# A change to a kernel

A Trainium2 kernel in raw Bass. Each change is traced through the code before it is run; then its result is given, and at the end why.

## The inputs

From the reference program:

~~~python
D_MODEL = 1024
BATCH = 1
SEQ = 256
DEPTH = 2
HEAD_DIM = 64
MEM_LEN = 256
MEM_HEADS = 4
MEM_WIDTH = MEM_HEADS * HEAD_DIM
MIX_WIDTH = D_MODEL
CONV_CH = MIX_WIDTH - MEM_WIDTH
CONV_WIDTH = 31
SWA_Q_HEADS = 12
SWA_KV_HEADS = 4
SWA_GROUP = SWA_Q_HEADS // SWA_KV_HEADS
SWA_Q_WIDTH = SWA_Q_HEADS * HEAD_DIM
SWA_KV_WIDTH = SWA_KV_HEADS * HEAD_DIM
WINDOW = 128
BLOCK = 128
D_FF_DENSE = 2816
N_EXPERTS = 8
TOP_K = 2
D_FF_EXPERT = 3584
N_EVEN = (DEPTH + 1) // 2
N_ODD = DEPTH // 2
RMS_EPS = 1e-6
LN_EPS = 1e-5
ALIBI_MAX_BIAS = 8.0
NEG_INF = -1e30
ROT_DIM = HEAD_DIM // 4
ROPE_THETA = 500000.0
DIL_GROUPS = ((128, 1), (512, 4), (2048, 16))
HEADS_PER_DIL_GROUP = 2
N_HEADS_A = len(DIL_GROUPS) * HEADS_PER_DIL_GROUP
N_HEADS_B = 6
N_HEADS_M = 4
MOBA_BLOCK = 256
MOBA_TOPK = 3
MOBA_Q_CHUNK = 32
N_MEM = 256
D_FF = 4 * D_MODEL
N_BRANCH = 3
WIDTH_A = N_HEADS_A * HEAD_DIM
WIDTH_A_OUT = HEADS_PER_DIL_GROUP * HEAD_DIM
WIDTH_B = N_HEADS_B * HEAD_DIM
def setup_inputs(seed=0):
    out = dict(first_inputs(seed))
    for name, value in second_inputs(seed + 1).items():
        if name != "x":
            out[name + "_2"] = value
    return out
def setup_inputs(seed=0):
    import zlib
    import numpy as np
    out = dict(_drawn_inputs(seed))
    spreads = {}
    factors = {'mem_norm_g': 4.192,
     'mem_k_norm_g': 8.0,
     'cv_memq_norm_g': 8.0,
     'sw_q_norm_g': 3.449,
     'sw_k_norm_g': 3.804,
     'sw_memq_norm_g': 8.0,
     'norm_mix_2': 3.961,
     'norm_mem_2': 8.0}
    for name, (base, spread) in spreads.items():
        noise = np.random.default_rng([zlib.crc32(name.encode()), seed]).standard_normal(out[name].shape)
        drawn = base * np.exp(spread * noise) if base else spread * noise
        out[name] = jnp.asarray(drawn.astype(out[name].dtype))
    for name, factor in factors.items():
        out[name] = (out[name] * factor).astype(out[name].dtype)
    return out
~~~

## The kernel

This version passes the check below. Parts that the changes do not touch are left out, as marked.

~~~python
import numpy as np
import concourse.bass as bass
from concourse import mybir
from contextlib import ExitStack
F32, F32R, I32 = mybir.dt.float32, mybir.dt.float32r, mybir.dt.int32
ACT, ALU, AX = mybir.ActivationFunctionType, mybir.AluOpType, mybir.AxisListType
P = 128
T = 2
S = T * P
D = 1024
KD = D // P
HD = 64
# ... lines 13 to 19 left out
NE, FFE = 8, 3584
# ... lines 21 to 23 left out
MAXJOB = 2 * TURN + 2
# ... lines 25 to 32 left out
BIG = 3.0e38
# ... lines 34 to 50 left out
    at, out = 0, {}
# ... lines 52 to 64 left out
    for i, (at, n) in enumerate(plan):
# ... lines 66 to 71 left out
SLOTS_SWA = [(0, 1), (2, 1), (4, 1), (6, 1), (8, 1), (0, 1), (2, 1), (4, 1)]
# ... lines 73 to 76 left out
def pair_stats(stat, i, n):
    lows = stat[:, 96:108] if n > 1 else stat[:, 80 + 4 * (i % 4):84 + 4 * (i % 4)]
    top = stat[:, 108:112] if n > 1 else lows
    c = 112 + 8 * (i % 4)
    return lows, top, stat[:, c:c + 4], stat[:, c + 4:c + 8]
def build(nc, d):
    ctx = ExitStack()
    with ctx:
        cursor = [16512]
        def sb(name, shape, dt, at=None):
            size = int(np.prod(shape[1:])) * 4
            if at is None:
                at = cursor[0]
                cursor[0] += (size + 31) // 32 * 32
            return nc.alloc_sbuf_tensor_at(name, shape, dt, offset=at)
# ... lines 92 to 100 left out
        region = cursor[0]
# ... lines 102 to 110 left out
        z = sb("z", [P, T, QKV2], F32, region)
        gates = sb("gates", [P, T, 3 * D], F32, region + 20480)
        chi = sb("chi", [P, KD, S], F32R, region + 45056)
        clo = sb("clo", [P, KD, S], F32R, region + 53248)
        u = sb("u", [P, FC, PAD + S], F32, region + 20480)
        cacc = sb("cacc", [P, FC, S], F32, region + 20480 + 6912)
        rall = sb("rall", [P, S], F32, region + 22528)
        upr = sb("upr", [P, 2, 512], F32, region + 23552)
        spare = sb("spare", [P, D], F32, region + 40704)
# ... lines 120 to 130 left out
        bias = sb("bias", [P, 12, T, S], F32, region + 20480)
        junk = sb("junk", [P, T, D], F32, pt_at)
        att = sb("att", [P, 2, S], F32, region + 63488)
# ... lines 134 to 136 left out
        morehi = sb("morehi", [P, EXTRA, 1024], F32R, region)
        morelo = sb("morelo", [P, EXTRA, 1024], F32R, region + 8192)
        x2hi = sb("x2hi", [P, KD, S], F32R, hn_at)
        x2lo = sb("x2lo", [P, KD, S], F32R, smx_at)
        diag = [sb(f"diag{k}", [P, TAPS_PE, P], F32, at) for k, at in enumerate(
            (region + 45056, region + 52224, region + 1024, region + 11264, region + 33536, smx_at))]
        small = sb("small", [P, NSM], F32)
        const = sb("const", [P, NCO], F32)
        stat = sb("stat", [P, 160], F32)
        def norm_cols(w, back=0):
            c = 2 * ((w.n["n"] - back) % 4)
            return stat[:, c:c + T]
# ... lines 149 to 157 left out
        jobpos = sb("jobpos", [P, T, MAXJOB], F32, region + 61952)
        jobgate = sb("jobgate", [P, T, MAXJOB], F32, region + 62112)
        jobcur = sb("jobcur", [P, 3, T], F32)
        sel = sb("sel", [P, T, 2 * P], F32R, region + 53248)
        selT = sb("selT", [P, T, P], F32R, region + 55296)
# ... lines 163 to 168 stand in the diff
            return small[:, c + a:c + a + (m if n is None else n)]
        def co(name, a=0, n=None):
            c, m = CO[name]
            return const[:, c + a:c + a + (m if n is None else n)]
        ident = co("ident")
# ... lines 174 to 179 left out
        class Signals:
            def __init__(self, q):
# ... lines 182 to 202 left out
                self.den = sem(q + "den")
                self.inv = sem(q + "inv")
                self.scaled = sem(q + "scaled")
# ... lines 206 to 210 left out
                self.rcopy = sem(q + "rcopy")
                self.pv = sem(q + "pv")
                self.ohi = sem(q + "ohi")
                self.ofree = sem(q + "ofree")
                self.va = sem(q + "va")
                self.vd = sem(q + "vd")
        A, B = Signals("a_"), Signals("b_")
# ... lines 218 to 299 left out
        class Walk:
            def __init__(self, e, s, chain=None):
                self.e, self.s, self.chain = e, s, chain
                self.key = "va" if chain is s.va else "vd"
# ... lines 304 to 312 left out
            def at(self, kind, plus=0):
                v = self.n[kind] + plus
                return v if self.it is None else self.it * self.per[kind] + v
# ... lines 316 to 335 left out
            def link(self, ins):
                self.need(self.mark(ins))
        def output_bank(w, i):
            return L[2 * ((w.n["g"] + 1) % 2) + i % 2]
        def score_bank(w, x):
            s = w.n["s"] + x
            return SC[s % 4] if s % 4 < 2 else L[2 * (w.n["g"] % 2) + s % 4 - 2]
        def lone_bank(w, x):
            return SC[x]
        def lone_output(w, i):
# ... lines 346 to 351 stand in the diff
                return SC[s % 4] if s % 4 < 2 else L[2 * (g % 2) + s % 4 - 2]
            return bank
        def head_bank(i):
            return (SC if i // 2 % 2 else TB)[i % 2]
        WINDOW_HEADS = [(6, "swk"), (0, "swq"), (2, "swq"), (4, "swq"), (8, "swmq")]
# ... lines 357 to 366 left out
        def _(e):
            def panels(s, source, n, first=0, it=None, per=0):
                for i in range(n):
                    p = first + i
                    v = p + 1 if it is None else it * per + (p + 1)
# ... lines 372 to 374 left out
            panels(A, lambda i: d["w1"][i], SLOTS)
            e.dma_start(mbuf[:, :, :], d["mem"].rearrange("(t p) n -> p t n", p=P)).then_inc(s_in[3], 16)
            panels(A, lambda i: d["w1"][SLOTS + i], SLOTS, SLOTS)
            e.dma_start(const[:, MASKS:NCO], d["const"][:, MASKS:NCO]).then_inc(s_masks, 16)
            first = 26
            panels(A, lambda i: d["w1"][2 * SLOTS + i], first - 2 * SLOTS, 2 * SLOTS)
            e.wait_ge(A.tdone, 8)
# ... lines 382 to 384 left out
            with e.Fori(0, turns) as k:
                for i in range(SLOTS):
                    p = first + i
                    e.wait_ge(A.lo, k * SLOTS + (p + 1))
                    e.dma_start(raw[:, p % SLOTS, :], d["w1"][bass.ds(k * SLOTS + p, 1)].rearrange("a p n -> p (a n)")
                                ).then_inc(A.raw[p % SLOTS], 16)
            done = first + turns * SLOTS
            panels(A, lambda i: d["w1"][done + i], PANELS_A - done, done)
            hout = d["out"].rearrange("(t p) n -> p t n", p=P)
            def expert_panel(expert, panel, slot, split):
                e.wait_ge(A.lo, split)
# ... lines 396 to 428 left out
        def _(e):
            e.memset(halfneg[:, :], -0.5).then_inc(s_lnp, 1)
            e.wait_ge(s_lnp, 1)
            def power(ready, v, src, n, done):
                e.wait_ge(ready, v)
                e.tensor_tensor(src, src, halfneg[:, 0:1].to_broadcast([P, n]), ALU.pow).then_inc(done, 1)
# ... lines 435 to 437 left out
            def heads(w, nh, at=32):
                power(w.s.hms, w.at("h", 1), stat[:, at:at + T * nh], T * nh, w.s.hr)
                w.n["h"] += 1
            w = Walk(e, A)
            def diagonals(c):
                for i in range(TAPS_PE):
                    for k in (2 * c, 2 * c + 1):
                        ins = e.tensor_scalar(diag[k][:, i, :], ident, sp("dww", k * TAPS + TAPS_V + i, 1), 1.0, ALU.mult, ALU.mult)
# ... lines 446 to 454 left out
            power(s_ln, 1, stat[:, 8:8 + T], T, s_lnp)
# ... lines 456 to 463 left out
            e.wait_ge(s_masks, 16)
            sloped(0, 3, 1, 4)
            row(w)
            sloped(2, 5, 6)
            heads(w, 8)
# ... lines 469 to 475 stand in the diff
            whose = R[:, 448:592].rearrange("p (a b) -> p a b", b=NE)
            tmp = R[:, 592:736].rearrange("p (a b) -> p a b", b=NE)
            off, total = R[:, 736:754], R[:, 18:20]
            all_jobs = [P, T, MAXJOB, NE]
            both = R[:, 768:1056].rearrange("p (t a b) -> p t a b", t=T, b=NE)
            whose_t = whose.unsqueeze(1).to_broadcast(all_jobs)
            gate = stat[:, 128:144]
# ... lines 483 to 488 left out
            def summed(dst, src):
                for n in (4, 2):
                    step(e.tensor_tensor(src[..., 0:n], src[..., 0:n], src[..., n:2 * n], ALU.add))
                step(e.tensor_tensor(dst, src[..., 0], src[..., 1], ALU.add))
# ... lines 493 to 495 left out
            step(e.tensor_scalar(off, off, float(P), 1000.0, ALU.mult, ALU.add))
            pos_t = pos.rearrange("p (t n) -> p t n", t=T)
            step(e.tensor_tensor(both, whose_t, pos_t.unsqueeze(2).to_broadcast(all_jobs), ALU.mult))
            summed(jobpos[:, :, :], both)
            step(e.tensor_tensor(jobpos[:, :, :], jobpos[:, :, :], off.unsqueeze(1).to_broadcast([P, T, MAXJOB]),
                                 ALU.subtract))
            e.wait_ge(s_ra, 1)
            step(e.tensor_tensor(gate, gate, chosen, ALU.mult))
            step(e.tensor_tensor(both, whose_t, gates_t.unsqueeze(2).to_broadcast(all_jobs), ALU.mult))
            summed(jobgate[:, :, :], both)
            summed(total, gates_t)
            step(e.tensor_tensor(total, total, halfneg[:, 0:1].to_broadcast([P, T]), ALU.pow))
            step(e.tensor_tensor(total, total, total, ALU.mult))
            step(e.tensor_tensor(jobgate[:, :, :], jobgate[:, :, :], total.unsqueeze(2).to_broadcast([P, T, MAXJOB]),
# ... lines 510 to 512 left out
            for l in range(2):
# ... lines 514 to 516 left out
                for n in range(2):
                    e.wait_ge(s_branch, 2 * l + n + 1)
                    e.wait_ge(w.s.free, w.at("g", 2 * n + 3))
                    for t in range(T):
                        y = hn[:, t, n * 512:(n + 1) * 512]
                        i = e.tensor_tensor(y, y, gates[:, t, D + n * 512:D + (n + 1) * 512], ALU.add)
# ... lines 523 to 525 left out
            for t in range(T):
                power(s_var, t + 1, stat[:, 18 + 4 * t:19 + 4 * t], 1, s_r)
        @block.scalar
        def _(e):
            act = nc.scalar.activation
            def split_to(w, target):
                while w.split < target:
# ... lines 533 to 540 left out
                    else:
                        e.wait_ge(loaded[slot], base if w.it is None else w.it * (16 * w.per["p"] // depth) + base)
                    hi, _, before = home(w, p)
                    q = before + SLOTS + 1
                    e.wait_ge(w.s.used, q if w.it is None else w.it * w.per["p"] + q)
# ... lines 546 to 582 left out
            def head_squares(w, parts):
                e.wait_ge(*parts[0])
# ... lines 585 to 603 left out
            def attention(w, pairs, slots, out=output_bank, between=None, parts=False, wide=False):
                plan = score_slots(slots)
                def exps(i, heads=(0, 1)):
                    n, causal, sinks, _ = pairs[i]
                    at = plan[i][0]
                    _, top, den, sunk = pair_stats(stat, i, n)
                    if n > 1:
                        e.wait_ge(w.s.mx, w.turn)
                    for x in heads:
                        if n == 1:
                            e.wait_ge(w.s.sfree, w.at("s", plan[i][2] + x + 1 + 4))
                        for t in range(T):
                            c = score_cols(causal, t)
                            s = score_tile(at + x)[:, t, 0:c] if n == 1 else SMX[:, at + 3 * x:at + 3 * x + 3, t, 0:c]
                            ins = act(s, s, ACT.Exp, bias=top[:, 2 * x + t:2 * x + t + 1], scale=-1.0,
                                      accum_out=den[:, 2 * x + t:2 * x + t + 1])
                        if sinks is not None:
                            ins = act(sunk[:, 2 * x:2 * x + 2], top[:, 2 * x:2 * x + 2], ACT.Exp,
# ... lines 622 to 624 left out
                def copies(i):
# ... lines 626 to 629 left out
                    c = S + P if pairs[i][1] else S
                    act(to[:, c:2 * S], TB[0][:, c:2 * S], ACT.Copy).then_inc(w.s.rcopy, 1)
                    w.n["r"] += 2
                    w.n["v"] += 1
                def pair_out(i):
                    e.wait_ge(w.s.oturn, w.at("o", 1))
                    act(chi[:, pairs[i][3], :], out(w, w.n["o"])[:, S:2 * S], ACT.Copy).then_inc(w.s.ohi, 1)
                    w.n["o"] += 1
                def inverse(i):
                    e.wait_ge(w.s.oturn, w.at("u", 1))
                    e.wait_ge(w.s.ofree, w.at("u", 1))
                    act(att[:, w.n["u"] % 2, :], out(w, w.n["u"])[:, S:2 * S], ACT.Copy).then_inc(w.s.inv, 1)
                    w.n["u"] += 1
                def wide_out(i):
                    e.wait_ge(w.s.scaled, w.at("o", 1))
                    act(chi[:, pairs[i][3], :], att[:, w.n["o"] % 2, :], ACT.Copy).then_inc(w.s.ohi, 1)
                    w.n["o"] += 1
                if wide:
                    return exps, copies, inverse, wide_out
                if parts:
                    return exps, copies, pair_out
                steps = steps_of([x[0] for x in pairs])
                exps(0)
                ahead = 2 if between is None else 1
                if between is None:
                    exps(1)
                else:
                    between(-1)
                for s in range(len(steps) + 2):
                    if s < len(steps):
                        i, j, _ = steps[s]
                        copies(i)
                    if between is not None:
                        between(s)
                    follows = s < len(steps) and j == 0 and i + ahead < len(pairs)
                    if follows:
                        exps(i + ahead, (0,))
                    if s >= 2 and steps[s - 2][2]:
                        pair_out(steps[s - 2][0])
# ... lines 669 to 678 stand in the diff
            act(stat[:, 8:9], u[:, 0, 0:1], ACT.Square)
            e.wait_ge(s_in[2], 16)
            act(junk[:, 0, :], h[:, 0, :], ACT.Square, accum_out=norm_cols(w)[:, 0:1]).then_inc(w.s.nss, 1)
            w.n["n"] += 1
            split_to(w, 1)
# ... lines 684 to 725 left out
            def silus(c):
                e.wait_ge(s_lsc, c + 1)
                for k in (2 * c, 2 * c + 1):
                    act(chi[:, k, :], cacc[:, k, :], ACT.Silu, scale=sp("lng", k, 1), bias=sp("lnb", k, 1))
# ... lines 730 to 739 left out
            attention(w, [(1, False, None, 6 + i) for i in range(2)], SLOTS_MEM, lone_output, between)
# ... lines 741 to 769 left out
                    ).then_inc(w.s.hact, 1)
            chunk(w, 4, last)
            window_squares(0)
            chunk(w, 4, last)
            split_to(w, w.n["p"] + 4)
            window_squares(1)
# ... lines 776 to 784 stand in the diff
            for i in range(10):
                if i < 8:
                    copies(i)
                if i == 0:
                    window_squares(2)
                if i < 6:
# ... lines 791 to 796 stand in the diff
            w.n["s"] += 16
            chunk(w, 4, last)
            turned_early(w, lambda k: sp("swf", k, 1))
            chunk(w, 4, last)
            w.ring = (deep, s_deep, PANELS_A)
            split_to(w, w.n["p"] + 2)
# ... lines 803 to 829 left out
            act(stat[:, 128:144], stat[:, 128:144], ACT.Exp).then_inc(s_ra, 1)
            e.wait_ge(s_tab, 1)
            turns = e.value_load(tab[0:1, 0:1], min_val=1, max_val=2)
            with e.Fori(0, turns) as it:
                w.loop(it, PER_TURN)
                for x in range(TURN):
                    for c in range(FFE // 256):
# ... lines 837 to 843 left out
                        if c == 3:
                            e.wait_ge(w.s.tdone, w.at("t", 1))
                            act(selT[:, :, 0:HD], TB[w.n["t"] % 2][:, 0:S].rearrange("p (t s) -> p t s", t=T)[:, :, 0:HD],
# ... lines 847 to 864 left out
            for l in range(2):
# ... lines 866 to 893 left out
                exps, copies, inverse, pair_out = attention(
# ... lines 895 to 1008 left out
        def _(e):
            v = nc.vector
            def split_to(w, target):
                while w.split < target:
# ... lines 1013 to 1019 left out
                    e.wait_ge(w.s.hi, q if w.it is None else w.it * w.per["p"] + q)
                    hi, lo, _ = home(w, p)
                    v.tensor_tensor(lo, slots[:, slot, :], hi.bitcast(F32), ALU.subtract).then_inc(w.s.lo, 1)
# ... lines 1023 to 1035 left out
            def mean_square(w):
                e.wait_ge(w.s.nss, w.at("n", 1))
                v.tensor_scalar(norm_cols(w), norm_cols(w), 1.0 / D, EPS, ALU.mult, ALU.add).then_inc(w.s.nms, 1)
# ... lines 1039 to 1104 left out
            def attention(w, pairs, slots, out=output_bank, scored=None, between=None, parts=False, bank=None, wide=False):
# ... lines 1106 to 1108 left out
                bank = bank or (lone_bank if parts or wide or scored is not None else score_bank)
                def scores(i, part=None):
                    masks, causal, starts, _, _ = pairs[i]
                    at, user, _ = plan[i]
                    n = len(masks)
                    lows, top, _, _ = pair_stats(stat, i, n)
                    if user is not None:
                        e.wait_ge(w.s.rdone, w.at("r", r0 - w.n["r"] + plan[user][2] + 2 * len(pairs[user][0])))
                    for j in range(n) if part is None else (part,):
                        for x in range(2):
                            e.wait_ge(w.s.sdone, w.at("s", x + 1))
                            tile = score_tile(at + x if n == 1 else at + 3 * x + j)
                            for t in range(T):
                                c = score_cols(causal, t)
                                ins = v.tensor_tensor_reduce(
                                    out=tile[:, t, 0:c], in0=bank(w, x)[:, t * S:t * S + c], in1=masks[j](x, t, c),
                                    op0=ALU.add, op1=ALU.min, scale=-1.0, scalar=starts[x],
# ... lines 1126 to 1132 left out
                if scored is not None:
                    return scores(scored)
                def copies(i):
# ... lines 1136 to 1139 left out
                    c = S + P if pairs[i][1] else S
                    v.tensor_copy(to[:, c:2 * S], TB[1][:, c:2 * S]).then_inc(w.s.rcopy, 1)
                    w.n["r"] += 2
                    w.n["v"] += 1
                def scaled(i):
                    _, _, den, sunk = pair_stats(stat, i, len(pairs[i][0]))
                    e.wait_ge(w.s.ex, w.at("a", i + 1))
                    if pairs[i][3]:
                        w.link(v.tensor_tensor(den, den, sunk, ALU.add))
                    w.link(v.reciprocal(den, den))
                    e.wait_ge(w.s.pv, w.at("v", v0 - w.n["v"] + plan[i][2] // 2 + len(pairs[i][0]) + 2))
                    rows = [P, T, 2, HD]
                    v.tensor_tensor(att[:, w.n["u"] % 2, :].rearrange("p (t x k) -> p t x k", t=T, x=2),
                                    out(w, w.n["u"])[:, 0:S].rearrange("p (t x k) -> p t x k", t=T, x=2),
                                    den.rearrange("p (x t) -> p t x", t=T).unsqueeze(3).to_broadcast(rows), ALU.mult
                                    ).then_inc(w.s.scaled, 1)
                    w.n["u"] += 1
                def pair_out(i):
                    tile = pairs[i][4]
                    e.wait_ge(w.s.ohi, w.at("o", 1))
                    v.tensor_tensor(clo[:, tile, :], out(w, w.n["o"])[:, S:2 * S], chi[:, tile, :].bitcast(F32), ALU.subtract
# ... lines 1161 to 1170 stand in the diff
                    e.wait_ge(w.s.inv, w.at("u", 1))
                    v.tensor_tensor(to, out(w, w.n["u"])[:, 0:S], to, ALU.mult).then_inc(w.s.scaled, 1)
                    w.n["u"] += 1
                def wide_out(i):
                    e.wait_ge(w.s.ohi, w.at("o", 1))
                    tile = pairs[i][4]
                    v.tensor_tensor(clo[:, tile, :], att[:, w.n["o"] % 2, :], chi[:, tile, :].bitcast(F32), ALU.subtract
                                    ).then_inc(w.s.ofree, 1)
                    w.n["o"] += 1
                if wide:
                    return scores, copies, denominators, wide_scaled, wide_out
                if parts:
                    return scores, copies, scaled, pair_out
                steps = steps_of([len(x[0]) for x in pairs])
                if between is None:
                    scores(0)
                    scores(1)
                for s in range(len(steps) + 2):
                    if between is not None:
                        between(s)
                    if s < len(steps):
                        i, j, _ = steps[s]
                        if j == 0 and i + 2 < len(pairs):
                            scores(i + 2)
                        copies(i)
                    if 1 <= s <= len(steps) and steps[s - 1][2]:
                        scaled(steps[s - 1][0])
                    if s >= 2 and steps[s - 2][2]:
                        pair_out(steps[s - 2][0])
                w.n["a"] += len(pairs)
            def plain(x, t, c):
                return zeros[:, 0:1].to_broadcast([P, c])
            def masked(name):
                return lambda x, t, c: mask[name][:, t * S:t * S + c]
            def add_rows(w, banks, n, done):
                for t in range(T):
                    x = h[:, t, n * 512:(n + 1) * 512]
                    i = v.tensor_tensor(x, banks[t][:, :], x, ALU.add)
                w.need(w.mark(i))
                e.sem_inc(w.s.free)
                e.sem_inc(done)
            w = Walk(e, A, A.vd)
            e.drain().then_inc(A.lo, SLOTS)
            e.drain().then_inc(A.free, 2)
# ... lines 1215 to 1220 stand in the diff
            e.wait_ge(s_x1, 16)
            w.link(v.tensor_tensor_reduce(out=junk[:, 1, :], in0=h[:, 1, :], in1=h[:, 1, :], op0=ALU.mult, op1=ALU.add,
                                          scale=1.0, scalar=0.0, accum_out=norm_cols(w)[:, 1:2]))
            mean_square(w)
            split_to(w, 1)
# ... lines 1226 to 1231 left out
            for name in ("cvq", "swq", "swmq"):
                v.tensor_scalar(sp(name), sp(name), HD ** -0.5, None, ALU.mult).then_inc(s_pre, 1)
# ... lines 1234 to 1236 left out
            v.tensor_tensor(rr[:, :, 1, :], router, rr[:, :, 0, :].bitcast(F32), ALU.subtract).then_inc(s_pre, 1)
# ... lines 1238 to 1243 left out
            def taps(n):
                for i in range(w.taps, w.taps + n):
# ... lines 1246 to 1248 left out
                    if tap == 0:
                        ins = v.tensor_scalar(cacc[:, k, :], u[:, k, 0:S], tapw, sp("dwb", k, 1), ALU.mult, ALU.add)
                    else:
                        w.need(marks[f])
                        ins = v.scalar_tensor_tensor(cacc[:, k, :], u[:, k, tap:tap + S], tapw, cacc[:, k, :],
                                                     ALU.mult, ALU.add)
# ... lines 1255 to 1265 left out
            def glu(c, banks):
                e.wait_ge(s_sig, c + 1)
                for f in range(2):
                    i = v.scalar_tensor_tensor(u[:, 2 * c + f, PAD:PAD + S], banks[0][:, f * S:(f + 1) * S],
                                               sp("bglu", 2 * c + f, 1), sg[:, 0, f * S:(f + 1) * S], ALU.add, ALU.mult)
                w.link(i)
                e.sem_inc(A.free)
                e.sem_inc(s_ev)
            def add_taps(c):
                e.wait_ge(s_tap, c + 1)
                w.need(ends[c])
                v.tensor_tensor(cacc[:, 2 * c:2 * c + 2, :], SC[c % 2][:, :].rearrange("p (a s) -> p a s", s=S),
                                cacc[:, 2 * c:2 * c + 2, :], ALU.add).then_inc(s_conv, 1)
# ... lines 1279 to 1288 left out
            e.sem_inc(A.free)
# ... lines 1290 to 1301 left out
            e.sem_inc(A.free)
# ... lines 1303 to 1318 left out
            for c in range(3):
                v.scalar_tensor_tensor(cacc[:, 2 * c:2 * c + 2, :], TB[0][:, 0:S].unsqueeze(1).to_broadcast([P, 2, S]),
                                       -1.0 / CONV, cacc[:, 2 * c:2 * c + 2, :], ALU.mult, ALU.add).then_inc(s_cen, 1)
# ... lines 1322 to 1324 left out
            v.tensor_scalar(stat[:, 8:8 + T], TB[1][:, S:S + T], 1.0 / CONV, LN_EPS, ALU.mult, ALU.add).then_inc(s_ln, 1)
# ... lines 1326 to 1331 left out
            for c in range(3):
                v.tensor_tensor(cacc[:, 2 * c:2 * c + 2, :], cacc[:, 2 * c:2 * c + 2, :],
                                TB[1][:, 0:S].unsqueeze(1).to_broadcast([P, 2, S]), ALU.mult).then_inc(s_lsc, 1)
            def lows(c):
                e.wait_ge(s_lhi, c + 1)
                v.tensor_tensor(clo[:, 2 * c:2 * c + 2, :], cacc[:, 2 * c:2 * c + 2, :],
                                chi[:, 2 * c:2 * c + 2, :].bitcast(F32), ALU.subtract).then_inc(s_llo, 1)
# ... lines 1339 to 1360 left out
            for t in range(T):
                i = v.tensor_scalar(sg[:, 1, t * P:(t + 1) * P], ident, norm_cols(w, 1)[:, t:t + 1], None, ALU.mult)
            i.then_inc(s_dg, 1)
            per_token = rall[:, :].unsqueeze(1).to_broadcast([P, 2, S])
            pair = lambda x: x.rearrange("p (a s) -> p a s", s=S)
            for c in range(FF1 // 256):
                banks = chunk(w, 4, last)
                if c == 0:
                    e.wait_ge(s_rall, 2)
                    w.link(v.tensor_copy(rall[:, :], SC[0][:, 0:S]))
                x, y = sg[:, c % 2, :], upr[:, c % 2, :]
                v.tensor_tensor(pair(x), pair(banks[0][:, :]), per_token, ALU.mult).then_inc(s_gr, 1)
                w.link(v.tensor_tensor(pair(y), pair(banks[1][:, :]), per_token, ALU.mult))
                e.sem_inc(A.free)
                e.wait_ge(s_silu, c + 1)
                w.link(v.tensor_tensor(x, x, y, ALU.mult))
                e.sem_inc(s_act)
                e.wait_ge(s_fhi, c + 1)
                v.tensor_tensor(flo[:, 2 * c:2 * c + 2, :], x.rearrange("p (a s) -> p a s", s=S),
                                fhi[:, 2 * c:2 * c + 2, :].bitcast(F32), ALU.subtract).then_inc(s_frdy, 1)
# ... lines 1381 to 1386 left out
            def scale(c):
                cols, _ = window_block(c)
                head_scale(w, z[:, :, cols[0]:cols[1]], 32 + 16 * c, (8, 8, 4)[c], 2 + c)
            def evicted(c, banks):
# ... lines 1391 to 1394 left out
                w.link(i)
                e.sem_inc(A.free)
# ... lines 1397 to 1407 left out
            scale(0)
            evicted(1, chunk(w, 4, last))
            split_to(w, w.n["p"] + 4)
            head_sums(w, window_block(1)[1], 48, 8)
            split_to(w, w.n["p"] + 5)
# ... lines 1413 to 1421 stand in the diff
            scores(1)
            split_to(w, w.n["p"] + 7)
            window_head(3)
            evicted(2, settled(w, 4))
            for i in range(10):
                if i == 3:
                    window_head(4)
                if i < 6:
                    if i < 4:
                        e.wait_ge(s_bias, (2, 3, 3, 4)[i])
# ... lines 1432 to 1445 stand in the diff
            add_rows(w, chunk(w, 4, last), 1, s_h)
            w.ring = (deep, s_deep, PANELS_A)
            split_to(w, w.n["p"] + 2)
            mean_square(w)
            for q in range(2, 4):
# ... lines 1451 to 1458 left out
            def token_low(t):
                v.scalar_tensor_tensor(toklo[:, t, :], h[:, t, :], norm_cols(w, 1)[:, t:t + 1],
                                       tokhi[:, t, :].bitcast(F32), ALU.mult, ALU.subtract).then_inc(s_tokl, 1)
# ... lines 1462 to 1467 left out
            v.tensor_tensor(stack, co("ident", 0, NE), co("ident", NE, NE), ALU.add)
# ... lines 1469 to 1473 left out
            w.link(v.tensor_tensor(lg, SC[1][:, 0:16].rearrange("p (t n) -> p t n", t=T),
                                   norm_cols(w, 1).unsqueeze(2).to_broadcast([P, T, NE]), ALU.mult))
            pairs = [P, T, NE, NE]
            gt, eq = (R[:, c:c + 128].rearrange("p (t a b) -> p t a b", t=T, b=NE) for c in (64, 192))
            low = co("low").rearrange("p (a b) -> p a b", b=NE)
            other, own = lg.unsqueeze(2).to_broadcast(pairs), lg.unsqueeze(3).to_broadcast(pairs)
            w.link(v.tensor_tensor(gt, other, own, ALU.is_gt))
            w.link(v.tensor_tensor(eq, other, own, ALU.is_equal))
            w.link(v.tensor_tensor(eq, eq, low.unsqueeze(1).to_broadcast(pairs), ALU.mult))
            w.link(v.tensor_tensor(gt, gt, eq, ALU.add))
            w.link(v.reduce_sum(R[:, 24:40].rearrange("p (t n) -> p t n", t=T), gt, axis=AX.X))
# ... lines 1485 to 1489 left out
            w.link(v.scalar_tensor_tensor(jobcur[:, 0, :], L[1][:, 0:16].rearrange("p (t n) -> p t n", t=T)[:, :, 0], 1.0,
                                          chosen.rearrange("p (t n) -> p t n", t=T)[:, :, 0], ALU.add, ALU.mult))
            for t in range(T):
                i = v.tensor_scalar(sel[:, t, P:S], co("iota"), 1.0, jobcur[:, 0, t:t + 1], ALU.add, ALU.is_equal)
# ... lines 1494 to 1502 left out
            wide = [P, MAXJOB, NE]
# ... lines 1504 to 1514 left out
            v.tensor_tensor(gates_t, lg, top.unsqueeze(2).to_broadcast([P, T, NE]), ALU.subtract).then_inc(s_rv, 1)
# ... lines 1516 to 1597 left out
            e.drain().then_inc(B.lo, SLOTS)
            e.drain().then_inc(B.tfree, 2)
            e.drain().then_inc(B.free, 1)
# ... lines 1601 to 1604 left out
            for l in range(2):
                w.layer(l)
                last = 2 * PANELS_B
                if l == 0:
                    gains(0)
                    for q in range(4):
                        split_to(w, min(q + 1, LOOK))
                        turned_group(w, q, lambda k: n2[:, k:k + 1], (x2hi, x2lo))
                        if q < 2:
                            add_scattered(q, turns, 0, (SC, L[2:4])[q])
                            if q == 0:
                                e.drain().then_inc(s_res, 3)
                    e.drain().then_inc(B.free, 1)
                    e.drain().then_inc(B.sfree, 4)
                    e.drain().then_inc(B.ofree, 2)
                    e.drain().then_inc(s_res, 1)
# ... lines 1621 to 1655 left out
                scores, copies, denominators, scaled, pair_out = attention(
# ... lines 1657 to 1774 left out
                for c in range(8):
# ... lines 1776 to 1783 left out
                    for b in range(2):
# ... lines 1785 to 1787 left out
                        v.tensor_tensor(flo[:, k:k + 2, :], sg[:, b, :].rearrange("p (a s) -> p a s", s=S),
                                        fhi[:, k:k + 2, :].bitcast(F32), ALU.subtract).then_inc(s_l2, 1)
# ... lines 1790 to 1812 left out
            for t in range(T):
# ... lines 1814 to 1824 left out
                v.tensor_scalar(mean, mean, 1.0 / D, EPS, ALU.mult, ALU.add).then_inc(s_var, 1)
# ... lines 1826 to 1829 left out
        def _(e):
            mm, tr = nc.tensor.matmul, nc.tensor.transpose
            def chunk_tokens(w, lhi, llo, panels, ntok=T, width=512, k0=0, before=None, pitch=512, at=0):
                e.wait_ge(w.s.free, w.at("g", 1))
                g, k, n = w.n["g"], k0, sum(panels)
                for step, tiles in enumerate(panels):
# ... lines 1836 to 1838 left out
                    phi, plo, _ = home(w, w.n["p"])
# ... lines 1840 to 1850 left out
            def chunk_rows(w, lhi, llo, n, done):
                e.wait_ge(w.s.free, w.at("g", 1))
                g, first = w.n["g"], n - SLOTS
                def panel(step, t):
                    phi, plo, _ = home(w, w.n["p"])
# ... lines 1856 to 1877 left out
            def chunk_features(w, before=None, hi=xhi, lo=xlo):
                e.wait_ge(w.s.free, w.at("g", 1))
                g = w.n["g"]
                for j in range(4):
# ... lines 1882 to 1884 left out
                    phi, plo, _ = home(w, w.n["p"])
# ... lines 1886 to 1946 left out
            def attention(w, pairs, slots, out=output_bank, scored=None, between=None, parts=False, bank=None, wide=False):
                plan = score_slots(slots)
                spare = 2 if bank is not None or not (parts or wide) and scored is None else 4
                bank = bank or (score_bank if spare == 2 else lone_bank)
                def scores(i, part=None):
                    for qp, key, _ in pairs[i][0] if part is None else pairs[i][0][part:part + 1]:
                        e.wait_ge(w.s.sfree, w.at("s", spare))
                        for t in range(T):
                            c = score_cols(pairs[i][1], t)
                            for x in range(2):
                                half = slice(x * HD, (x + 1) * HD)
# ... lines 1958 to 1962 left out
                if scored is not None:
                    return scores(scored)
                if not parts and not wide:
                    e.wait_ge(w.s.free, w.at("g", 2))
                def transposes(i, j):
                    n, at, causal = len(pairs[i][0]), plan[i][0], pairs[i][1]
                    e.wait_ge(w.s.rcopy, w.at("r", 2))
                    for x in range(2):
                        tile = score_tile(at + x if n == 1 else at + 3 * x + j)
                        for kt in range(2):
                            for t in range(kt if causal else 0, T):
                                ins = tr(TB[x][:, kt * S + t * P:kt * S + (t + 1) * P], tile[:, t, kt * P:(kt + 1) * P],
                                         ident)
                        ins.then_inc(w.s.rdone, 1)
                    w.n["r"] += 2
                def values(i, j, later):
                    parts, causal = pairs[i]
                    if j == 0:
                        e.wait_ge(w.s.ofree, w.at("o", 1))
                    e.wait_ge(w.s.rcopy, w.at("r", 2 - 2 * later))
                    blocks = [(t, x, kt) for t in range(T) for x in range(2) for kt in range(t + 1 if causal else T)]
                    for n, (t, x, kt) in enumerate(blocks):
                        at = (2 * t + x) * HD
                        ins = mm(out(w, w.n["o"])[:, at:at + HD], PT[:, w.n["v"] % 2, x, kt * S + t * P:kt * S + (t + 1) * P],
                                 parts[j][2](x, kt), start=(j == 0 and n == 0),
                                 stop=(j == len(parts) - 1 and n == len(blocks) - 1), skip_group_check=True)
                    ins.then_inc(w.s.pv, 1)
                    w.n["v"] += 1
                    if j == len(parts) - 1:
                        w.n["o"] += 1
                def out_turn():
                    e.wait_ge(w.s.scaled, w.at("u", 1))
                    for t in range(T):
# ... lines 1996 to 2007 stand in the diff
                            ins = mm(o[x * HD:(x + 1) * HD, q:S], parts[j][2](x, kt),
                                     PT[:, w.n["v"] % 2, x, kt * S + q:(kt + 1) * S], start=(j == 0 and kt == 0),
                                     stop=(j == len(parts) - 1 and kt == T - 1), skip_group_check=True)
                    ins.then_inc(w.s.pv, 1)
                    w.n["v"] += 1
# ... lines 2013 to 2019 stand in the diff
                    return scores, lambda i: e.wait_ge(w.s.ex, w.at("a", i + 1)), transposes, wide_values
                if parts:
                    return scores, lambda i: e.wait_ge(w.s.ex, w.at("a", i + 1)), transposes, values, out_turn
                if between is None:
                    scores(0)
                    scores(1)
                steps = steps_of([len(x[0]) for x in pairs])
                for s in range(len(steps) + 2):
                    if between is not None:
                        between(s)
                    if s < len(steps):
                        i, j, _ = steps[s]
                        if j == 0:
                            if i + 2 < len(pairs):
                                scores(i + 2)
                            e.wait_ge(w.s.ex, w.at("a", i + 1))
                        transposes(i, j)
                    if 1 <= s <= len(steps):
                        values(*steps[s - 1][0:2], 1 if s < len(steps) else 0)
                    if s >= 2 and steps[s - 2][2]:
                        out_turn()
                w.n["a"] += len(pairs)
                return lambda i: e.wait_ge(w.s.ofree, w.at("o", i + 3 - len(pairs)))
            def mem_pairs(q0):
                return [([(q0 + i, mkT[:, i, :],
                           lambda x, kt, i=i: mkv[:, kt, 256 + (2 * i + x) * HD:256 + (2 * i + x + 1) * HD])], False)
                        for i in range(2)]
            e.drain().then_inc(A.used, SLOTS)
            e.drain().then_inc(A.rcopy, 2)
            e.drain().then_inc(A.pv, 2)
            w = Walk(e, A)
# ... lines 2051 to 2071 left out
            e.wait_ge(A.zrdy, 1)
            turn(w, [(c * S + t * P, z[:, t, c * P:(c + 1) * P]) for c in range(2) for t in range(T)])
            taps(2, 0, TAPS_PE)
            e.wait_ge(A.zrdy, 2)
# ... lines 2076 to 2100 left out
            def out_panel(c, j):
                e.wait_ge(w.s.lo, w.at("p", 1 + SLOTS))
                slot = w.n["p"] % SLOTS
                for kk in range(2):
                    k = 2 * j + kk
                    for t in range(T):
                        row = slice(t * P, (t + 1) * P)
                        for q, (x, y) in enumerate(((chi, whi), (chi, wlo), (clo, whi))):
# ... lines 2109 to 2124 left out
            placed = attention(w, memory, SLOTS_MEM, lone_output, None, out_panels)
# ... lines 2126 to 2148 left out
            def window_head(i):
                for c in range(2):
                    for t in range(T):
                        at = WINDOW_COLS[i] + c * P
                        ins = tr(TB[WINDOW_BANK[i]][:, c * S + t * P:c * S + (t + 1) * P], z[:, t, at:at + P], ident)
                ins.then_inc(w.s.hturn, 1)
# ... lines 2155 to 2162 stand in the diff
                    e.wait_ge(w.s.tfree, w.at("t", 2))
                    e.wait_ge(A.zrdy, 3)
                    window_head(0)
                    window_head(1)
                if panel == 3:
# ... lines 2168 to 2170 left out
                    scores(0)
                    scores(1)
            chunk_tokens(w, xhi, xlo, FULL, before=first_scores)
            e.wait_ge(A.zrdy, 4)
            window_head(2)
            window_head(3)
            for i in range(10):
                if i == 3:
                    e.wait_ge(A.zrdy, 5)
                    e.wait_ge(w.s.rcopy, w.at("r", 2))
                    window_head(4)
                if i < 6:
# ... lines 2183 to 2188 left out
                    scores(i + 2)
                if i < 8:
                    scored(i)
                    if i in (0, 3):
                        e.wait_ge(w.s.hdve, 2 if i == 0 else 3)
                    transposes(i, 0)
                if 1 <= i < 9:
# ... lines 2196 to 2203 stand in the diff
            chunk_tokens(w, chi, clo, FULL, before=lambda i: placed(2 * i + 1))
            chunk_tokens(w, chi, clo, FULL, before=early(w, h, (s_h, 5)))
            idle = L[2 * (w.n["g"] % 2)]
            def logits(begin, end):
                for k in range(begin, end):
                    mm(SC[0][0:2 * NE, 0:S], rr[:, k].rearrange("p a n -> p (a n)"), xhi[:, k, :],
# ... lines 2210 to 2308 left out
            e.drain().then_inc(B.used, SLOTS)
# ... lines 2310 to 2314 left out
            e.wait_ge(A.nhn, 1)
# ... lines 2316 to 2320 left out
            e.drain().then_inc(B.rcopy, 2)
            e.drain().then_inc(B.pv, 2)
            for l in range(2):
# ... lines 2324 to 2350 left out
                scores, scored, transposes, values = attention(
                    w, [blocks[0], blocks[1], dilated, blocks[2]] + mem_pairs(12), SLOTS_HYB,
                    out=fixed_output(g0 + 1), wide=True)
                def gate(bank, step):
                    e.wait_ge(w.s.lo, w.at("p", 1 + SLOTS))
                    phi, plo, _ = home(w, w.n["p"])
# ... lines 2357 to 2437 left out
                e.wait_ge(w.s.ofree, w.at("o", 2))
# ... lines 2439 to 2444 left out
                def products(banks, lhi, llo, k, cols, start, stop):
                    phi, plo, _ = home(w, w.n["p"])
# ... lines 2447 to 2456 left out
                for n in range(2):
# ... lines 2458 to 2460 left out
                    products(SC, chi, clo, 0, near, True, True).then_inc(s_one, 1)
# ... lines 2462 to 2525 left out
    both = np.stack([x.reshape(k // 256, 2, P, n // 256, 256).transpose(3, 0, 2, 1, 4) for x in (a, b)], axis=4)
# ... lines 2527 to 2529 left out
def constants():
# ... lines 2531 to 2537 left out
    inv = (1.0 / (np.float32(500000.0) ** (np.arange(0, 16, 2, dtype=np.float32) / np.float32(16)))).astype(np.float32)
# ... lines 2539 to 2541 left out
    wide = lambda v: np.broadcast_to(v.reshape(1, -1), (P, v.size))
    c = dict(
        ident=np.eye(P), tri=(i[:, None] < i[None, :]), ones=np.ones((P, P)), iota=wide(i),
# ... lines 2545 to 2551 left out
def kernel(**a):
# ... lines 2553 to 2567 left out
    for l in range(2):
        pa, pb, pm = (chunks_of(a[f"w_proj_{b}_2"][l]) for b in "abm")
        w2 += [chunks_of(a["w_mem_kv_2"][l]), chunks_of(a["w_in_2"][l])]
        for n in range(2):
            parts = [x.reshape(P, 2, 512)[:, :k] for x, k in ((pa[n], 1), (pb[2 * n], 2), (pb[2 * n + 1], 1), (pm[n], 2))]
# ... lines 2573 to 2575 left out
    parts = dict(
# ... lines 2577 to 2595 left out
~~~

## The check

Each version is built for the chip and then run in the instruction-level simulator with its race detector on. The run must end, and the outputs must be finite and agree with the reference within bounds. A version can fail by a data race, a semaphore race, a deadlock, NaN or inf, wrong values, a read of memory that it has not written, or a refusal by the build. The simulator fills memory that was never written with NaN and refuses most reads of bytes that still belong to an earlier tile.

## Change 1, to the kernel above

~~~diff
--- before.py
+++ after.py
@@ -163,6 +163,7 @@
         rr = sb("rr", [P, KD, 2, NE], F32R, region + 61440)
         tab = sb("tab", [1, 1 + MAXJOB], I32)
         dens = sb("dens", [P, T, 2, HD], F32, region + 62464)
+        dens2 = sb("dens2", [P, T, 2, HD], F32, region + 19456)
         assert cursor[0] <= 229344, cursor[0]
         def sp(name, a=0, n=None):
             c, m = SM[name]
@@ -346,6 +347,8 @@
             return SC[i % 2]
         def fixed_output(g):
             return lambda w, i: L[2 * (g % 2) + i % 2]
+        def spread_den(w, i):
+            return (dens, dens2)[i % 2] if w.s is A else dens
         def rotated_bank(g):
             def bank(w, x):
                 s = w.n["s"] + x
@@ -469,7 +472,13 @@
             sloped(9, 7, 10)
             heads(w, 8, 48)
             sloped(8, 11)
+            def window_low(i):
+                e.wait_ge(w.s.ohi, i + 3)
+                e.tensor_tensor(clo[:, i, :], att[:, i % 2, :], chi[:, i, :].bitcast(F32), ALU.subtract
+                                ).then_inc(w.s.ofree, 1)
             heads(w, 4, 64)
+            for i in range(8):
+                window_low(i)
             row(w)
             R = scratch
             lg, chosen, pos = R[:, 0:16], R[:, 40:56], R[:, 320:336]
@@ -669,10 +678,12 @@
                     if follows:
                         exps(i + ahead, (1,))
                 w.n["a"] += len(pairs)
+                w.n["u"] += len(pairs)
                 w.n["s"] += sum(2 * x[0] for x in pairs)
             e.dma_start(h[:, 1, :], d["x"][P:S, :]).then_inc(s_x1, 16)
             e.dma_start(const[:, 0:MASKS], d["const"][:, 0:MASKS]).then_inc(s_in[0], 16)
             e.dma_start(small[:, :], d["small"]).then_inc(s_in[1], 16)
+            e.drain().then_inc(A.inv, 2)
             w = Walk(e, A, A.va)
             last = PANELS_A
             e.wait_ge(s_pre, 1)
@@ -776,9 +787,9 @@
             split_to(w, w.n["p"] + 5)
             window_head(0)
             chunk(w, 4, last)
-            exps, copies, pair_out = attention(
+            exps, copies, inverse, pair_out = attention(
                 w, [(1, True, SWA_PAIRS[i], i) for i in range(6)] + [(1, False, None, 6 + i) for i in range(2)],
-                SLOTS_SWA, parts=True)
+                SLOTS_SWA, wide=True)
             exps(0)
             window_head(2)
             exps(1)
@@ -791,6 +802,8 @@
                     exps(i + 2, (0,))
                 if i >= 2:
                     pair_out(i - 2)
+                if 1 <= i < 9:
+                    inverse(i - 1)
                 if i < 6:
                     exps(i + 2, (1,))
             w.n["a"] += 8
@@ -1161,10 +1174,12 @@
                                     ).then_inc(w.s.ofree, 1)
                     w.n["o"] += 1
                 def denominators(i):
-                    _, _, den, _ = pair_stats(stat, i, len(pairs[i][0]))
+                    _, _, den, sunk = pair_stats(stat, i, len(pairs[i][0]))
                     e.wait_ge(w.s.ex, w.at("a", i + 1))
+                    if pairs[i][3]:
+                        w.link(v.tensor_tensor(den, den, sunk, ALU.add))
                     w.link(v.reciprocal(den, den))
-                    v.tensor_copy(dens[:, :], den.rearrange("p (x t) -> p t x", t=T).unsqueeze(3).to_broadcast(
+                    v.tensor_copy(spread_den(w, i)[:, :], den.rearrange("p (x t) -> p t x", t=T).unsqueeze(3).to_broadcast(
                         [P, T, 2, HD])).then_inc(w.s.den, 1)
                 def wide_scaled():
                     to = att[:, w.n["u"] % 2, :]
@@ -1215,6 +1230,7 @@
             e.drain().then_inc(A.tfree, 2)
             e.drain().then_inc(A.sfree, 4)
             e.drain().then_inc(A.ofree, 2)
+            e.drain().then_inc(A.den, 2)
             v.memset(u[:, :, 0:PAD], 0.0).then_inc(s_pre, 1)
             v.memset(zeros[:, :], 0.0)
             last = PANELS_A
@@ -1413,9 +1429,9 @@
             window_head(1)
             split_to(w, w.n["p"] + 6)
             scale(1)
-            scores, copies, scaled, pair_out = attention(
+            scores, copies, denominators, scaled, _ = attention(
                 w, [([sloped(SWA_PAIRS[i])], True, [nsink[:, k:k + 1] for k in SWA_PAIRS[i]], True, i) for i in range(6)]
-                + [([plain], False, [BIG, BIG], False, 6 + i) for i in range(2)], SLOTS_SWA, parts=True,
+                + [([plain], False, [BIG, BIG], False, 6 + i) for i in range(2)], SLOTS_SWA, wide=True,
                 bank=rotated_bank(w.n["g"] + 1))
             e.wait_ge(s_bias, 1)
             scores(0)
@@ -1432,14 +1448,13 @@
                     scores(i + 2)
                 if i < 8:
                     copies(i)
+                    denominators(i)
                 if i == 2:
                     scale(2)
                 if 1 <= i < 9:
-                    scaled(i - 1)
+                    scaled()
                 if i == 1:
                     head_sums(w, window_block(2)[1], 64, 4)
-                if i >= 2:
-                    pair_out(i - 2)
             w.n["a"] += 8
             add_rows(w, chunk(w, 4, last), 0, s_h)
             turned_early(w, lambda k: sp("swf", k, 1))
@@ -1996,12 +2011,12 @@
                         ins = tr(out(w, w.n["u"])[:, S + t * P:S + (t + 1) * P], att[:, w.n["u"] % 2, t * P:(t + 1) * P], ident)
                     ins.then_inc(w.s.oturn, 1)
                     w.n["u"] += 1
-                def wide_values(i, j):
+                def wide_values(i, j, later=0):
                     parts, causal = pairs[i]
                     o = out(w, w.n["o"])
                     if j == 0 and w.at("o", -1) > 0:
                         e.wait_ge(w.s.scaled, w.at("o", -1))
-                    e.wait_ge(w.s.rcopy, w.at("r", 2))
+                    e.wait_ge(w.s.rcopy, w.at("r", 2 - 2 * later))
                     for kt in range(T):
                         q = kt * P if causal else 0
                         for x in range(2):
@@ -2013,7 +2028,7 @@
                     if j == len(parts) - 1:
                         e.wait_ge(w.s.den, w.at("o", 1))
                         for t in range(T):
-                            ins = tr(o[:, S + t * P:S + (t + 1) * P], dens[:, t].rearrange("p x k -> p (x k)"), ident)
+                            ins = tr(o[:, S + t * P:S + (t + 1) * P], spread_den(w, i)[:, t].rearrange("p x k -> p (x k)"), ident)
                         ins.then_inc(w.s.oturn, 1)
                         w.n["o"] += 1
                 if wide:
@@ -2155,8 +2170,8 @@
             def window_pair(p):
                 return ([(p, qkT[:, 6 + p // 3, :], lambda x, kt: z[:, kt, 1024 + (2 * (p // 3) + x) * HD:
                                                                     1024 + (2 * (p // 3) + x + 1) * HD])], True)
-            scores, scored, transposes, values, out_turn = attention(
-                w, [window_pair(p) for p in range(6)] + mem_pairs(8), SLOTS_SWA, parts=True,
+            scores, scored, transposes, values = attention(
+                w, [window_pair(p) for p in range(6)] + mem_pairs(8), SLOTS_SWA, wide=True,
                 bank=rotated_bank(w.n["g"] + 1))
             def first_scores(panel):
                 if panel == 2:
@@ -2196,8 +2211,6 @@
                     if i == 1:
                         e.wait_ge(w.s.free, w.at("g", 2))
                     values(i - 1, 0, 1 if i < 8 else 0)
-                if i >= 2:
-                    out_turn()
             w.n["a"] += 8
             def placed(i):
                 e.wait_ge(w.s.ofree, w.at("o", i + 3 - 8))
~~~

### Trace

1. The diff in order.
- `dens2`: 1024 bytes per partition, region+19456..20480, no cursor growth.
- `spread_den`: alternates `dens`/`dens2` on A, only `dens` on B.
- Pool: eight `window_low` calls after `heads(w, 4, 64)`, writing `clo` and raising A.ofree.
- ACT: `w.n["u"]` added in plain attention, A.inv primed to 2, window `attention` made wide, `inverse` added at trips 1..8.
- DVE: `sunk` added in `denominators`, A.den primed to 2, `denominators(i)` and argument-less `scaled()` in the loop, `pair_out` removed.
- PE: `later` in `wide_values`, its transpose source `spread_den`, window unpack of four names, `out_turn` removed.

2. Does `dens2` hit live bytes? `z` starts at region and `gates` at region+20480, so a `z` row can be 2560 floats (10240 bytes). The window's columns (768 q, 256 k, 256 v, 256 memory q) would end at 1536, so row t=1 ends at 10240+6144=16384. `diag[3]` starts at 11264; with the 7168-byte spacing of the first two it ends by 18432 at the latest. `u` and `bias` begin at 20480. The EXTRA rows of `morehi`/`morelo` begin at 0 and 8192. Feed-forward data, whose placement is left out, is followed by `z` evictions over the same area after its chunk has finished. The location of `deep` is left out. No printed tenant collides.

3. Is `dens` at region+62464 free on A? `jobgate` starts at 62112 and holds 2*MAXJOB floats, within 160 bytes by the spacing of `jobpos`; `att` starts at 63488. `dens` ends exactly there, and `rr` ends at 61952. No overlap in the printed list.

4. Counters entering the window. The memory attention ran two pairs. PE o=2; DVE u=2; ACT o=2 and now u=2. A.scaled=2, A.oturn=2, A.ohi=2, A.pv primed and advanced as before. A.ofree = 2 (drain) + 2 (`pair_out`) = 4. A.inv=2 and A.den=2 from the new drains. First needs: PE den≥3, ACT oturn≥3, DVE inv≥3, ACT `wide_out` scaled≥3. Each is met by exactly the first window event. The priming constants fit.

5. Pair 0. DVE trip 0: `copies(0)`, then `denominators(0)` waits ex, adds `sunk`, links, takes the reciprocal, links, fills `dens`, den=3. PE trip 1: free wait, `values(0,0,1)`: scaled≥1 holds, rcopy is at("r",0), the count of copies for pair 0 after trip 1's transposes have advanced r by 2. It then waits den≥3, transposes, oturn=3. ACT trip 1: `inverse(0)` waits oturn≥3 and ofree≥3, writes `att[0]`, inv=3. DVE trip 1: `scaled()` waits inv≥3, multiplies, scaled=3. ACT trip 2: `pair_out(0)` writes `chi` tile 0, ohi=3. Pool `window_low(0)` waits ohi≥3, ofree=5.

6. Middle trip 4. PE `values(3)`: o=5, scaled≥4, meaning pair 1 scaled; pair 1 used the same bank parity. ACT `pair_out(2)` waits scaled≥5, then `inverse(3)` waits oturn≥6 and ofree≥6, which is `window_low(1)`; that needs ohi≥4, given by `pair_out(1)` at ACT trip 3. `att[1]` is therefore free of Pool's read before ACT rewrites it. Last: `inverse(7)` at trip 8 waits ofree≥10, `window_low(5)`; `pair_out(7)` runs at trip 9. Every index is covered once.

7. Can DVE overwrite a denominator tile that PE still reads? `denominators(i)` precedes `scaled()` for i-1 within trip i. At trip i-1 DVE waited for inv of pair i-2, which ACT raised after oturn of pair i-2. The tile reused at i is that of i-2, so the read has completed. A single tile would not be covered; two are.

8. Could Pool's position deadlock? `heads(w, 4, 64)` needs `head_sums` on DVE trip 1, after `scaled()` for pair 0. That needs PE trip 1 and ACT trip 1, whose ofree waits (3) are already met. DVE `scale(2)` at trip 2 follows Pool's power, which stands before `window_low(0)`. The first inverse needing Pool is `inverse(2)` at trip 3, ofree≥5. `row(w)` concerns the norm after the projection, so it depends on all eight lows and not the reverse. PE's zrdy≥5 at trip 3 needs only DVE trip 2. No cycle.

9. `den` columns repeat every four pairs. ACT `exps(i+2)` at trip i rewrites those of pair i-2. ACT waited oturn of i-2 at trip i-1, and PE gave that after the den wait, so DVE's reciprocal and copy are finished. `top` and `lows` are ordered as before through ex and scores.

10. Wide layout. `o[x*HD:(x+1)*HD, q:S]` puts features on partitions and tokens on columns, matching `chi`. For a causal pair, kt=1 uses PT columns 384..511, which the copies starting at `S + P` fill. start is set at kt=0 for both x; these touch partitions 0-63 and 64-127. The Trainium skill (PSUM page) says a `first_mm` matmul clears bits in its bank only over the quadrants it writes, so head 1 does not clear head 0. The denominator transpose comes after the sums and clears bits, not data; it writes columns S..2S only.

11. PSUM sharing. ACT reads the bank after oturn, DVE after inv, PE rewrites after scaled of two pairs before. `wide_out` and Pool read `att`, SBUF only, so Pool's inability to touch PSUM is respected. The DVE multiply has one PSUM input. Output banks keep the `output_bank` parity, with u and o both even at the start on each engine.

12. PE projection: `placed(i)` waits ofree ≥ 10+i+3-8 = i+5, and `window_low(i)` raises it to 4+i+1 = i+5. `clo` is complete for each tile read. DVE's last `ofree` increment precedes Pool's first through scaled, then ohi, so the two incrementers do not mix.

13. B keeps its single `dens`. The `sunk` branch depends on B's flags, whose lines are left out; a false flag leaves it unchanged. Unpack arities match: four for ACT and PE, five for DVE, and `scaled()` takes no argument. `later` defaults to 0.

14. The Pool subtraction writes F32R from fp32 operands; the Trainium skill does not say anything against that on this engine, and this two-input elementwise work is slower there.

15. Weighing: no certain fault appears. The riskiest new access is ACT's rewrite of `att` against Pool's read, closed by `e.wait_ge(w.s.ofree, w.at("u", 1))` with the primed 2. The residue is the unseen tenants around `dens2` and B's flags. The forecast is a pass.

Verdict before the run: it passes the check (chance of passing: 77 in 100).

### Result

The version passed the check. It also gave the right result on a Trainium2 chip.

## Why change 1 passed

A near version failed with a data race:

~~~text
PsumBankConflict: PSUM bank conflict (core 0): Activation READ(L0) and the earlier PE WRITE(L0) both use PSUM bank 0, partitions 0-31, and nothing orders them: the earlier instruction is PE instruction #2217 and engine Activation is only synchronized with PE instructions through #2208.
Prior Instruction I-23374 :  PE Matmult out=[dt.float32@L0_set+384:[[512, 128], [1, 128]]] in=[dt.float32@const_98_set:[[3212, 128], [1, 128]], dt.float32@dens_109_set+128:[[256, 128], [1, 128]]] start_tensor_calc=True stop_tensor_calc=True is_transpose=True tile_size=(128, 128) tile_position=(0, 0)  update:S[a_oturn]++1
[cut]
~~~

From that version to this one:

~~~diff
--- before.py
+++ after.py
@@ -679,4 +679,5 @@
                         exps(i + ahead, (1,))
                 w.n["a"] += len(pairs)
+                w.n["u"] += len(pairs)
                 w.n["s"] += sum(2 * x[0] for x in pairs)
             e.dma_start(h[:, 1, :], d["x"][P:S, :]).then_inc(s_x1, 16)
~~~

The easiest place to break is the ACT copy in `inverse`. It reads columns `S:2 * S` of an output bank into which PE transposes the denominators. Its guard is `e.wait_ge(w.s.oturn, w.at("u", 1))`.

The earlier memory attention on ACT advances `o` in its `pair_out`, but never `u`. PE has already raised `a_oturn` twice there. The added `w.n["u"] += len(pairs)` brings ACT's `u` to 2, so the first window `inverse` waits for 3, which only the new transpose supplies. `ofree` likewise becomes 3, against 4 already raised.

The near version lacks only this line. There `u` is 0, the first wait asks for 1, and it passes at once. The message fits: ACT reads L0, while the PE transpose writes `L0_set+384` from `dens_109_set+128` with `update:S[a_oturn]++1`. Offset 384 is `S + P`, the second tile, from the `dens` used by even pairs. That is likely window pair 0. ACT is ordered with PE only through #2208, and the write is #2217.

The deciding rule, stated by the message and also by the Trainium skill's PSUM page, is that accesses by two engines to one bank and quadrant must be ordered. The count that meets it comes from the code.

The trace in hindsight. The forecast was right. Step 4 decided it: u=2 on ACT against A.oturn=2, so the first window wait needs 3. Steps 5, 6, 7, 9 and 12 carry that count through the output banks, `att`, the denominator tiles and the projection, and their numbers recount correctly. Steps 2 and 13 leaned on left-out lines (`deep`, EXTRA, B's flags). The passing run settles, for the simulator, the doubts about tenants around `dens2` and B's `sunk` flag; the chip run shows a right result only.

To carry over. When a later section starts waiting on a semaphore through a counter that an earlier section did not advance on that engine, compare the counter at entry with the increments already made. Here a counter two behind turned a completion wait into one already satisfied, and exposed a PSUM bank.
